# A change to a kernel

A Trainium2 kernel in raw Bass. Each change is traced through the code before it is run; then its result is given, and at the end why.

## The inputs

From the reference program:

~~~python
D_MODEL = 2048
BATCH = 1
SEQ = 256
DEPTH = 1
SB_HEADS = 8
SB_HEAD_DIM = 128
SB_WIDTH = SB_HEADS * SB_HEAD_DIM
Q_BLOCK = 128
S5_WIDTH = 1024
S5_GROUP = 16
S5_GROUPS = S5_WIDTH // S5_GROUP
S5_STATE = 64
ML_HEADS = 4
ML_HEAD_DIM = 256
ML_WIDTH = ML_HEADS * ML_HEAD_DIM
ML_CHUNK = 64
ML_CONV = 4
N_GROUPS = 4
EXPERTS_PER_GROUP = 8
N_EXPERTS = N_GROUPS * EXPERTS_PER_GROUP
TOP_K = 2
EXPERT_FF = 256
EPS = 1e-6
IN_SIZES = (SB_WIDTH, SB_WIDTH, SB_WIDTH,
            S5_WIDTH,
            ML_WIDTH, ML_WIDTH, ML_WIDTH, ML_WIDTH,
            ML_HEADS, ML_HEADS,
            D_MODEL, D_MODEL, D_MODEL)
IN_COLS = sum(IN_SIZES)
HEAD_DIM = 128
BRANCH_WIDTH = D_MODEL // 2
N_BRANCH = 3
PLE_DIM = 256
NORM_EPS = 1e-6
LRU_BLOCK = 64
LRU_BLOCKS = BRANCH_WIDTH // LRU_BLOCK
CONV_WIDTH = 4
LRU_C = 8.0
NSA_HEADS = BRANCH_WIDTH // HEAD_DIM
NSA_KV_HEADS = 2
NSA_GROUP = NSA_HEADS // NSA_KV_HEADS
NSA_KV_WIDTH = NSA_KV_HEADS * HEAD_DIM
CMP_BLOCK = 32
def setup_inputs(seed=0):
    out = dict(first_inputs(seed))
    for name, value in second_inputs(seed + 1).items():
        if name != "x":
            out[name + "_2"] = value
    return out
def setup_inputs(seed=0):
    import zlib
    import numpy as np
    out = dict(_drawn_inputs(seed))
    spreads = {}
    factors = {'norm_mix_g': 8.0,
     'norm_moe_g': 5.444,
     'final_g': 3.04,
     'b_ada': 2.825,
     'ml_conv': 4.292,
     'ml_i_bias': 47.757,
     'ml_f_bias': 3.688,
     's5_lam_re': 64.0,
     's5_lam_im': 63.056,
     's5_log_dt': 64.0,
     's5_b_re': 64.0,
     's5_b_im': 64.0,
     's5_c_re': 64.0,
     's5_c_im': 64.0,
     's5_w_glu': 6.478,
     'moe_b_group': 8.0,
     'moe_b_router': 6.919,
     'ln_gain_2': 3.398,
     'conv_b_2': 2.718,
     'lru_ba_2': 42.013,
     'lru_bx_2': 32.702,
     'cmp_pos_2': 8.0,
     'nsa_q_gain_2': 8.0,
     'nsa_k_gain_2': 8.0,
     'fox_q_gain_2': 8.0,
     'fox_k_gain_2': 8.0,
     'ple_gain_2': 8.0}
    for name, (base, spread) in spreads.items():
        noise = np.random.default_rng([zlib.crc32(name.encode()), seed]).standard_normal(out[name].shape)
        drawn = base * np.exp(spread * noise) if base else spread * noise
        out[name] = jnp.asarray(drawn.astype(out[name].dtype))
    for name, factor in factors.items():
        out[name] = (out[name] * factor).astype(out[name].dtype)
    return out
~~~

## The kernel

This version passes the check below. Parts that the changes do not touch are left out, as marked.

~~~python
import concourse.bass as bass
from concourse import mybir
F32 = mybir.dt.float32
F32R = mybir.dt.float32r
ALU = mybir.AluOpType
ACT = mybir.ActivationFunctionType
AX = mybir.AxisListType.X
ds = bass.ds
P = 128
T = 256
D = 2048
# ... lines 12 to 17 stand in the diff
NEG = -1e30
TWO_PI = 6.283184
SB_SCALE = 128 ** -0.5
ML_SCALE = 256 ** -0.5
N_EXP, N_GRP, PER_GRP = 32, 4, 8
CAP = 32
# ... lines 24 to 30 left out
TEAMS = [tuple(t for t in range(TEAM * q, TEAM * q + TEAM) if t < TILES) for q in TEAM_ORDER]
# ... lines 32 to 84 left out
def build(nc, dr):
# ... lines 86 to 108 left out
    ident = sb("ident", [P, P])
    ones = sb("ones", [P, P])
# ... lines 111 to 144 left out
    merged = sb("merged", [P, DT, T], at=M0)
    ptmp1 = sb("ptmp1", [P, DT, T], at=D0 + 16384)
# ... lines 147 to 154 stand in the diff
    for n, s in [("ph", [P, 4, T]), ("sin", [P, 4, T]), ("cos", [P, 4, T]), ("t1", [P, 2, T]), ("t2", [P, 2, T])]:
        A[n] = ar("A_" + n, s)
    srots = [None, None, sb("A_srot2", [P, 2, T], at=M0), sb("A_srot3", [P, 2, T], at=M0 + 2048)]
# ... lines 158 to 164 stand in the diff
    for n, s in [("y5sg", [P, 2, 2 * T]), ("sg", [P, 2, T])]:
        A[n] = ar("A_" + n, s)
    ar = Area(D0 + 16384, M0)
    B = {}
# ... lines 169 to 176 stand in the diff
    for n in ["li", "lf", "e", "l", "b", "g", "m", "t"]:
        B[n] = ar("B_r" + n, [P, T])
# ... lines 179 to 184 left out
    for n, s in [("bias", [P, 64]), ("L", [P, 2, 64]), ("gmax", [P, 2]), ("eg", [P, 2, 4]), ("gsum", [P, 2]),
# ... lines 186 to 188 left out
                 ("wi", [P, 2, 8]), ("gates", [P, 2, 4, 8]), ("tri", [P, 80]), ("wsq", [P, 2, T]),
# ... lines 190 to 216 left out
    C = {}
# ... lines 218 to 220 left out
        C[n] = ar("C_" + n, s, dt)
# ... lines 222 to 224 left out
    ar = Area(M0, S0)
    for n, s in [("ks", [P, 4, T]), ("vtok", [P, 4, 2, P]), ("q", [P, T]), ("ng", [P, 2, T]), ("lg", [P, 2, T]),
# ... lines 227 to 233 stand in the diff
        C[n] = ar("C_" + n, s)
# ... lines 235 to 241 stand in the diff
        E[n] = ar("E_" + n, s)
    for n in ["f", "e", "l", "c"]:
        E[n] = ar("E_r" + n, [8, T])
# ... lines 245 to 248 left out
    acc = nc.alloc_psum_tensor("acc", [P, 4, 512], F32)
    wk = nc.alloc_psum_tensor("wk", [P, 4, 512], F32)
# ... lines 251 to 287 left out
    sc_done = nc.alloc_semaphore("sc_done")
    zm_ready = nc.alloc_semaphore("zm_ready")
    soft_ready = nc.alloc_semaphore("soft_ready")
    spm_ready = nc.alloc_semaphore("spm_ready")
    cum_done = nc.alloc_semaphore("cum_done")
    arg_ready = nc.alloc_semaphore("arg_ready")
# ... lines 294 to 297 left out
    pv_done = nc.alloc_semaphore("pv_done")
# ... lines 299 to 328 left out
    den_done = nc.alloc_semaphore("den_done")
# ... lines 330 to 334 left out
    bsc_used = nc.alloc_semaphore("bsc_used")
# ... lines 336 to 372 left out
    c_d = nc.alloc_semaphore("c_d")
    c_a = nc.alloc_semaphore("c_a")
    c_p = nc.alloc_semaphore("c_p")
    d_d = nc.alloc_semaphore("d_d")
    d_a = nc.alloc_semaphore("d_a")
# ... lines 378 to 396 left out
    ND_D, ND_A = 18, 6
    D_MX, D_P, D_RQ, D_PT = 5, 10, 12, 4
# ... lines 399 to 404 stand in the diff
        return p % 3 == 2
    def up_bank(p):
# ... lines 407 to 412 left out
    def _(sp):
        for k in range(4):
            sp.dma_start(stage[:, k, :], dr["ada"][k]).then_inc(load[k], 16)
        with sp.Fori(1, ADA_TURNS) as i:
            for k in range(4):
                sp.wait_ge(ada_used, i * 4 + (k - 3))
                sp.dma_start(stage[:, k, :], dr["ada"][i * 4 + k]).then_inc(load[k], 16)
        for k in range(4):
            sp.wait_ge(ada_used, NADA - 3 + k)
            sp.dma_start(stage[:, k, :], dr["sb"][k]).then_inc(load[k], 16)
        with sp.Fori(1, SB_TURNS) as i:
            for k in range(4):
                sp.wait_ge(sb_done, i * 4 + (k - 3))
                sp.dma_start(stage[:, k, :], dr["sb"][i * 4 + k]).then_inc(load[k], 16)
        for k in range(4):
            sp.wait_ge(sb_done, N_SB - 3 + k)
            sp.dma_start(stage[:, k, :], dr["main"][k]).then_inc(load[k], 16)
        def put(k, n):
            sp.wait_ge(hi_ready, n - 3)
# ... lines 432 to 510 left out
    def _(pe):
        def mm(o, w, r, start=True, stop=True):
            return pe.matmul(o, w, r, start=start, stop=stop)
# ... lines 514 to 582 left out
        def gm(o, w, r, start=False, stop=False):
            return pe.matmul(o, w, r, start=start, stop=stop, skip_group_check=True)
# ... lines 585 to 655 left out
        def stage_a(g, s):
            def bu(j):
# ... lines 658 to 662 left out
                rs = slice(32 * j, 32 * j + 32)
# ... lines 664 to 670 left out
                        last = mm(wk[32 * j:32 * j + 32, 3, 0:T], A["cm"][:, j, c, :], srots[j][:, c, :], c == 0, c == 1)
                last.then_inc(cmm_done, 1)
# ... lines 673 to 681 stand in the diff
                last.then_inc(vt_done, 1)
                bu(0)
            if g is not None:
                plain(0, g)
            else:
                pe.wait_ge(yh_ready, 7)
# ... lines 688 to 700 stand in the diff
            if s is not None:
                bu(2)
# ... lines 703 to 727 left out
        def columns():
            pe.wait_ge(row_d, 6)
            for st in range(2):
                last = pe.transpose(wk[:, 0, 4 * st:4 * st + 4], B["g"][0:4, st * P:(st + 1) * P], ident[0:4, 0:4])
            last.then_inc(row_t, 1)
        base_b = BASE["ml"]
        def stage_b(g, s):
            if s is not None:
                if g is not None:
# ... lines 737 to 746 stand in the diff
                pe.wait_ge(evac_done, base_b + s * 8 + 6)
                for st in range(2):
                    for dt in range(2):
                        last = pe.transpose(wk[:, 2, st * T + dt * P:st * T + (dt + 1) * P],
                                            B["v"][:, dt, st * P:(st + 1) * P], ident[:])
                last.then_inc(bvt_done, 1)
            for j in range(8):
                if g is not None:
                    wide(*slot(base_b + j, g, 2), mid=columns if j == 1 and s is None else None)
                elif j < 4:
                    opening("p_ml", j, 6)
# ... lines 758 to 770 stand in the diff
        with pe.Fori(1, 4) as i:
            stage_b(i, i - 1)
# ... lines 773 to 864 left out
        def turn(p):
            rows = CAP * len(TEAMS[p])
# ... lines 867 to 876 left out
        def combine(p):
            rows = CAP * len(TEAMS[p])
# ... lines 879 to 961 left out
        for tt in range(2):
            last = pe.transpose(wk[:, 0, 64 * tt:64 * tt + 24], C["bf"][0:24, tt * P:(tt + 1) * P], ident[0:24, 0:24])
        last.then_inc(c0_p, 1)
        for kv in range(2):
# ... lines 966 to 987 left out
        def compressed():
# ... lines 989 to 992 left out
            for kv in range(2):
                for j in range(2):
                    last = mm(wk[0:16, 3, kv * P:(kv + 1) * P], C["hidc"][:, 2 + j, kv * 16:kv * 16 + 16], C["cw2"][:, 2 + j, :],
                              j == 0, j == 1)
            last.then_inc(c0_p, 1)
        def compressed_sum():
            pe.wait_ge(c0_d, 21)
            mm(wk[:, 0, 0:32], ones[:], C["kvsq"][:, 0, 0:32]).then_inc(c0_p, 1)
        base_c = BASE["nsa"]
        def stage_c(g, s, kv):
            def scores():
                pe.wait_ge(evac_done, base_c + 4 * s + 1)
                if isinstance(s, int) and s == 0:
# ... lines 1006 to 1012 stand in the diff
                for j in range(2):
                    mm(wk[:, 2, j * T:(j + 1) * T], C["wab"][:, j, :], C["uc"][:])
                for tt in range(2):
                    last = mm(wk[:, 3, T + 16 * tt:T + 16 * tt + 16], C["q"][:, tt * P:(tt + 1) * P], C["kcn"][:, kv, :])
                last.then_inc(c_p, 1)
            def sums():
# ... lines 1019 to 1021 left out
                for tt in range(2):
                    last = mm(wk[:, 3, T + 32 + tt:T + 33 + tt], C["qs"][:, tt * P:(tt + 1) * P], ones[:, 0:1])
                last.then_inc(c_p, 1)
# ... lines 1025 to 1032 stand in the diff
            def values():
                pe.wait_ge(c_a, s * NC_A + (1 + C_PT))
                o = wk[:, 3, 0:T]
                for i in range(2):
                    mm(o, C["vtok"][:, 2 * i + kv, 0, :], C["pT"][:, i, 0:T], i == 0, False)
                    pe.matmul(wk[:, 3, P:T], C["vtok"][:, 2 * i + kv, 1, :], C["pT"][:, i, T:T + P], start=False, stop=False,
                              skip_group_check=True)
                mm(o, C["vct"][:, kv, :], C["pcT"][:, :], False, True).then_inc(c_p, 1)
# ... lines 1041 to 1076 left out
        def columns():
            pe.wait_ge(rowf_d, 2)
            for tt in range(2):
                last = pe.transpose(wk[:, 0, 8 * tt:8 * tt + 8], E["c"][:, tt * P:(tt + 1) * P], ident[0:8, 0:8])
            last.then_inc(rowf_t, 1)
        def stage_d(g, s):
            def scores():
                pe.wait_ge(d_d, s * ND_D + D_FIRST)
                mm(wk[:, 2, 0:T], ones[0:8, :], E["rm"][:, :])
                for st in range(2):
# ... lines 1087 to 1098 stand in the diff
                for tt in range(2):
                    mm(wk[:, 1, T + tt:T + tt + 1], E["qks"][:, 0, tt * P:(tt + 1) * P], ones[:, 0:1])
                mm(wk[:, 1, 0:T], ones[:], E["qks"][:, 1, :]).then_inc(d_p, 1)
            def values():
                pe.wait_ge(d_a, s * ND_A + (2 + D_PT))
                mm(wk[:, 3, 0:P], E["vtok"][:, 0, :], E["pT"][:, 0:P])
                mm(wk[:, 3, P:T], E["vtok"][:, 0, :], E["pT"][:, P:T], True, False)
                mm(wk[:, 3, P:T], E["vtok"][:, 1, :], E["pT"][:, T:T + P], False, True).then_inc(d_p, 1 if g is not None else 2)
# ... lines 1107 to 1156 left out
    def _(act):
        def fn(o, i, f, **kw):
            return act.activation(o, i, f, **kw)
# ... lines 1160 to 1171 left out
        def to(o, k, f=ACT.Identity, cols=1, **kw):
# ... lines 1173 to 1211 left out
        sp = A["s5p"]
# ... lines 1213 to 1435 left out
        def rows_out(p):
            rows = CAP * len(TEAMS[p])
# ... lines 1438 to 1460 left out
        def silu(p):
            rows = CAP * len(TEAMS[p])
# ... lines 1463 to 1524 left out
        fn(C["sp4"][:, 8:16], C["sp4"][:, 8:16], ACT.Ln, bias=col("one")).then_inc(c0_a, 1)
        for kv in range(2):
            for c in range(4):
# ... lines 1528 to 1530 left out
                if c == 3:
                    for ct in range(2):
                        cs = slice(ct * P, (ct + 1) * P)
                        fn(hid_rows[:, kv, cs], wk[0:32, 1 - kv, cs], ACT.Silu).then_inc(evac_done, 1)
# ... lines 1535 to 1541 left out
        def stage_c(g, s, kv):
            if s is not None:
                act.wait_ge(c_p, s * 5 + 3)
                fn(C["ri"][:, 0, :], wk[:, 2, 0:T], ACT.Sigmoid, bias=col("lru_ba", s)).then_inc(c_a, 1)
                fn(C["ri"][:, 1, :], wk[:, 2, T:2 * T], ACT.Sigmoid, bias=col("lru_bx", s)).then_inc(c_a, 1)
                act.wait_ge(c_a, s * NC_A + 2)
                fn(C["th"][:], C["ri"][:, 0, :], ACT.Tanh,
                   scale=C["sp4"][:, s:s + 1] if isinstance(s, int) else C["sp4"][:, ds(s, 1)]).then_inc(c_a, 1)
                if g is not None:
# ... lines 1551 to 1557 stand in the diff
                fn(C["av"][:], C["ri"][:, 0, :], ACT.Exp,
                   scale=C["sp4"][:, 16 + s:17 + s] if isinstance(s, int) else C["sp4"][:, ds(s + 16, 1)]).then_inc(c_a, 1)
            if g is not None:
                k, q = slot(base_c, g)
                b0 = col("b2", g * 4 + B2["nsa"])
                def evac_q():
                    fn(C["q"][:], acc[:, k, 0:T], ACT.Identity, bias=b0)
                    fn(C["qs"][:], acc[:, k, 0:T], ACT.Square, bias=b0).then_inc(evac_done, 1)
                step(k, q, evac_q)
            def root():
                fn(C["rq"][:], C["rq"][:], ACT.Sqrt).then_inc(c_a, 1)
            if s is not None:
# ... lines 1570 to 1574 left out
                fn(C["pT"][:], wk[:, 0:2, 0:384], ACT.Copy).then_inc(c_a, 1)
                fn(C["pcT"][:], wk[0:16, 0:2, 384:512], ACT.Copy).then_inc(c_a, 1)
            if g is not None:
                k, q = slot(base_c + 1, g)
                b = col("b2", g * 4 + (B2["nsa"] + 1))
                def evac():
                    fn(C["ng"][:, 0, :], acc[:, k, 0:T], ACT.Identity, bias=b)
                    fn(C["ng"][:, 1, :], acc[:, k, 0:T], ACT.Sigmoid, bias=b).then_inc(evac_done, 1)
# ... lines 1583 to 1592 left out
                def evac():
                    fn(C["lg"][:, 0, :], acc[:, k, 0:T], ACT.Identity, bias=b3)
                    fn(C["lg"][:, 1, :], acc[:, k, 0:T], ACT.Sigmoid, bias=b3).then_inc(evac_done, 1)
# ... lines 1596 to 1609 left out
        act.dma_start(E["mask"][:], dr["mask_neg"]).then_inc(constE_in, 16)
        fn(E["e"][:], foxf[0:8, :], ACT.Abs).then_inc(rowf_a, 1)
        act.wait_ge(rowf_a, 1)
        fn(E["e"][:], E["e"][:], ACT.Exp, scale=-1.0).then_inc(rowf_a, 1)
        act.wait_ge(rowf_a, 2)
        fn(E["l"][:], E["e"][:], ACT.Ln, bias=vec[0:8, VC["one"]:VC["one"] + 1]).then_inc(rowf_a, 1)
        base_d = BASE["fox"]
        def stage_d(g, s):
            if s is not None:
                act.wait_ge(d_p, s * 5 + 2)
# ... lines 1620 to 1626 stand in the diff
                    fn(E["pT"][:], wk[:, 1, 0:384], ACT.Copy).then_inc(d_a, 1 if g is not None else 3)
                if g is not None:
                    k, q = slot(base_d + j, g)
                    b = col("b2", g * 4 + (B2["fox"] + j))
                    def evac():
                        fn(E["qk"][:, j, :], acc[:, k, 0:T], ACT.Identity, bias=b)
                        fn(E["qks"][:, j, :], acc[:, k, 0:T], ACT.Square, bias=b).then_inc(evac_done, 1)
                    step(k, q, evac)
            if g is not None:
                act.wait_ge(d_d, 3 if s is None else s * ND_D + (D_FIRST + D_RQ))
                fn(E["rk"][:], E["rk"][:], ACT.Sqrt).then_inc(d_a, 1)
                fn(E["rq"][:], E["rq"][:], ACT.Sqrt).then_inc(d_a, 1)
                k, q = slot(base_d + 2, g)
                step(k, q, to(E["v"][:], k, bias=col("b2", g * 4 + (B2["fox"] + 2))))
                k, q = slot(base_d + 3, g)
                b = col("b2", g * 4 + (B2["fox"] + 3))
                def evac():
                    fn(E["fg"][:, 0, :], acc[:, k, 0:T], ACT.Identity, bias=b)
                    fn(E["fg"][:, 1, :], acc[:, k, 0:T], ACT.Sigmoid, bias=b).then_inc(evac_done, 1)
                step(k, q, evac)
        heads(act, stage_d)
        act.wait_ge(d_d, 8 * ND_D + D_FIRST)
# ... lines 1649 to 1679 left out
    def _(dve):
        def tt(o, a, b, op):
            return dve.tensor_tensor(o, a, b, op)
        def ts(o, a, s1, op0, s2=None, op1=None):
            return dve.tensor_scalar(o, a, s1, s2, op0, op1) if op1 else dve.tensor_scalar(o, a, s1, None, op0)
        def stt(o, a, s, b, op0, op1):
            return dve.scalar_tensor_tensor(out=o, in0=a, scalar=s, in1=b, op0=op0, op1=op1)
        def cp(o, a):
            return dve.tensor_copy(o, a)
        def red(o, a, op):
            return dve.tensor_reduce(o, a, AX, op)
# ... lines 1691 to 1702 left out
        MUL, ADD, SUB, MAX, MIN = ALU.mult, ALU.add, ALU.subtract, ALU.max, ALU.min
# ... lines 1704 to 1792 left out
        stt(a1[:], mod[:, 16:32], 1.0, vec[:, VC["g_mix"]:VC["g_mix"] + 16], ADD, MUL).then_inc(mod_ready, 1)
# ... lines 1794 to 1797 left out
        def tables(s):
# ... lines 1799 to 1801 left out
            tt(A["ph"][:], A["iota"][:].unsqueeze(1).to_broadcast(b3), phase, MUL).then_inc(tab_step, 1)
# ... lines 1803 to 1805 left out
            stt(A["sin"][:], A["sin"][:], -MAGIC, A["ph"][:], ADD, SUB).then_inc(tab_step, 1)
# ... lines 1807 to 1809 left out
            stt(A["cos"][:], A["cos"][:], -MAGIC, A["ph"][:], ADD, SUB).then_inc(tab_step, 1)
            dve.wait_ge(tab_step, done.next())
            ts(A["cos"][:], A["cos"][:], -0.25, MAX, 0.75, MIN).then_inc(frac_ready, 1)
        def stage_a(g, s):
            if s is None:
                tables(0)
                return
# ... lines 1817 to 1823 stand in the diff
            cr = A["craw"][:].rearrange("p j c h -> p j (c h)")
            tt(A["c1"][:].rearrange("p j c h -> p j (c h)"), cr, bc(12), MUL)
            tt(A["c2"][:].rearrange("p j c h -> p j (c h)"), cr, bc(13), MUL).then_inc(vo_ch, 1)
            dve.wait_ge(vo_ch, done.next())
            tt(A["cm"][:, :, 0, :], A["c1"][:, :, 0, :], A["c2"][:, :, 1, :], SUB)
            stt(A["cm"][:, :, 1, :], A["c2"][:, :, 0, :], -1.0, A["c1"][:, :, 1, :], MUL, SUB).then_inc(cm_ready, 1)
            dve.wait_ge(sb_evac, s * 4 + 8)
            ts(A["du"][:], A["u"][:], vcol("s5_d", s), MUL).then_inc(du_ready, 1)
            def rotate(j):
# ... lines 1833 to 1845 left out
                tt(A["vr"][:, 1, :], A["t1"][:, 1, :], A["t2"][:, 0, :], SUB).then_inc(vo_ch, 1)
                dve.wait_ge(vo_ch, done.next())
                r = s5[:, 3, ds(s * 4 + j, 1)].to_broadcast([P, T])
# ... lines 1849 to 1854 left out
                tt(srots[j][:, 0, :], A["t1"][:, 0, :], A["t2"][:, 1, :], SUB)
                tt(srots[j][:, 1, :], A["t2"][:, 0, :], A["t1"][:, 1, :], ADD).then_inc(srot_ready, 1)
            rotate(0)
            dve.wait_ge(zm_ready, s + 1)
            dve.wait_ge(soft_ready, s + 1)
            stt(A["sp"][:], A["zm"][:], 0.0, A["soft"][:], MAX, ADD).then_inc(vo_ch, 1)
            dve.wait_ge(vo_ch, done.next())
# ... lines 1862 to 1868 stand in the diff
            rotate(3)
            dve.wait_ge(yh_ready, s + 1)
            tt(yl[:, s, :], wk[:, 0, 0:T], yh[:, s, :].bitcast(F32), SUB).then_inc(yl_ready, 1)
            dve.wait_ge(cmm_done, s + 1)
            tt(A["y5"][:, s, :], wk[:, 3, 0:T], A["du"][:], ADD).then_inc(y5_ready, 1)
# ... lines 1874 to 1878 left out
        def side_sum(name, t):
            for n in side_halves(name, t):
# ... lines 1881 to 1889 left out
                else:
                    dve.wait_ge(side_used, n - 1)
                    stt(o, src, c, o, MUL, ADD).then_inc(side_used, 1)
        def scale2():
            dve.wait_ge(mod_ready, 5)
            stt(a2[:], mod[:, 64:80], 1.0, vec[:, VC["g_moe"]:VC["g_moe"] + 16], ADD, MUL).then_inc(mod_ready, 1)
# ... lines 1896 to 1955 left out
        stt(B["lf"][r4, :], B["lf"][r4, :], 0.0, B["l"][r4, :], MIN, SUB).then_inc(row_d, 1)
# ... lines 1957 to 1959 left out
        tt(B["g"][r4, :], B["li"][r4, :], B["b"][r4, :], SUB).then_inc(row_d, 1)
        dve.wait_ge(row_d, done.next())
        dve.tensor_tensor_scan(B["m"][r4, :], one_row(4), B["g"][r4, :], 0.0, MUL, MAX).then_inc(row_d, 1)
        dve.wait_ge(row_d, done.next())
        ts(B["rows"][r4, 0, :], B["m"][r4, :], -1.0, MUL).then_inc(row_d, 1)
        dve.wait_ge(row_d, done.next())
        stt(B["rows"][r4, 1, :], B["b"][r4, :], -1.0, B["m"][r4, :], MUL, SUB).then_inc(row_d, 1)
        dve.wait_ge(row_d, done.next())
        dve.wait_ge(row_t, 1)
        cp(B["gcol"][:], wk[:, 0, 0:8]).then_inc(row_done, 1)
# ... lines 1970 to 1975 left out
        def stage_b(g, s):
            if s is not None:
# ... lines 1978 to 1989 stand in the diff
                n = base_b + j
                dve.wait_ge(evac_done, n + 1 + g * 8)
# ... lines 1992 to 1995 left out
                for tap in range(1, 4):
                    dve.wait_ge(vb_conv, g * 12 + (j * 3 + tap))
                    stt(B["cv"][:, j, :], B["raw"][:, j, tap:tap + T], w(tap), B["cv"][:, j, :], MUL, ADD).then_inc(vb_conv if tap < 3 else conv_ready, 1)
            if g is not None:
                conv(0)
            if s is not None:
                dve.wait_ge(den_done, s + 1)
                ts(B["ad"][:], wk[:, 2, 0:T], -1.0, MUL).then_inc(vb_ch, 1)
                dve.wait_ge(vb_ch, done.next())
                tt(B["ad"][:], wk[:, 2, 0:T], B["ad"][:], MAX).then_inc(vb_ch, 1)
                dve.wait_ge(vb_ch, done.next())
                dve.wait_ge(emt_ready, s + 1)
                tt(B["ad"][:], B["ad"][:], B["emt"][:], MAX).then_inc(vb_ch, 1)
                dve.wait_ge(vb_ch, done.next())
                dve.reciprocal(B["rec"][:], B["ad"][:]).then_inc(vb_ch, 1)
                dve.wait_ge(vb_ch, done.next())
                dve.wait_ge(num_done, s + 1)
                tt(B["y"][:], wk[:, 3, :].rearrange("p (c t) -> p c t", c=2), B["rec"][:].unsqueeze(1).to_broadcast([P, 2, T]), MUL).then_inc(vb_ch, 1)
# ... lines 2014 to 2036 left out
        def add_squares(t):
            dve.wait_ge(sq_done, t + 1)
            if t:
                dve.wait_ge(vo_d, t)
                ins = tt(rms_red[:], rms_red[:], wsq[:, t % 2, :], ADD)
            else:
                ins = cp(rms_red[:], wsq[:, 0, :])
# ... lines 2044 to 2058 left out
        L = R["L"]
# ... lines 2060 to 2063 left out
        for h in range(2):
            ins = stt(L[:, h, :], acc[:, k, h * 64:(h + 1) * 64], rinv[:, h:h + 1], R["bias"][:], MUL, ADD)
# ... lines 2066 to 2072 left out
        def rank(dst, a, b, v, n, tri):
# ... lines 2074 to 2079 left out
            for h in range(2):
                ins = tt(b[:, h], b[:, h], tri, MUL)
# ... lines 2082 to 2115 left out
        for h in range(2):
            ins = tt(R["gates"][:, h], R["oh"][:, h].unsqueeze(2).to_broadcast([P, 4, 8]),
# ... lines 2118 to 2121 left out
        for h in range(2):
            ins = tt(R["pick"][:, h], R["oh"][:, h].unsqueeze(2).to_broadcast([P, 4, 8]),
# ... lines 2124 to 2163 left out
        def pick_rows(g):
# ... lines 2165 to 2171 left out
            for h in range(2):
                for a in range(3):
                    q = TEAM_ORDER[3 * g + a]
                    dve.wait_ge(pick_half, 6 * g + 3 * h + a + 1)
                    ins = stt(pick_at[:, h, a * P:(a + 1) * P], R["iota"][:, 0:P], R["off"][:, 1, h, q:q + 1],
# ... lines 2177 to 2186 left out
        def collect(p):
            dve.wait_ge(comb_used, 8 * p)
            for i in range(8):
                dve.wait_ge(comb_done, 8 * p + i + 1)
                for j in range(2):
                    t = 2 * i + j
                    ins = stt(x[:, t, :], wk[:, i % 4, j * T:(j + 1) * T], mod[:, 80 + t:81 + t], x[:, t, :], MUL, ADD)
# ... lines 2194 to 2214 left out
        def hidden(p):
            rows = CAP * len(TEAMS[p])
# ... lines 2217 to 2220 left out
        def turned(p):
            rows = CAP * len(TEAMS[p])
# ... lines 2223 to 2329 left out
        ts(C["ks"][:], C["ks"][:], vcol("nsa_q"), MUL).then_inc(c0_d, 1)
# ... lines 2331 to 2337 left out
        def stage_c(g, s):
            def variance():
                ts(C["rq"][:], wk[:, 3, T + 32:T + 34], 1.0 / (P * SB_SCALE ** 2), MUL, EPS / SB_SCALE ** 2, ADD).then_inc(c_d, 1)
            if s is None:
# ... lines 2342 to 2344 left out
                dve.reciprocal(C["rq"][:], C["rq"][:]).then_inc(c_d, 1)
# ... lines 2346 to 2352 left out
            for tap in range(1, 4):
                stt(C["uc"][:], C["raw"][:, tap:tap + T], w(tap), C["uc"][:], MUL, ADD).then_inc(c_d, 1)
                dve.wait_ge(c_d, done.next())
            assert done.n == C_UC
# ... lines 2357 to 2363 stand in the diff
            for tt_ in range(2):
                ins = stt(C["zc"][:, tt_, :], wk[:, 3, T + 16 * tt_:T + 16 * tt_ + 16], C["rq"][:, tt_:tt_ + 1], C["mcmp"][:, tt_, :], MUL, ADD)
# ... lines 2366 to 2372 stand in the diff
            dve.wait_ge(c_d, done.next())
            ts(C["mx"][:, 0:6], C["mx"][:, 0:6], NEG / 10, MAX, -1.0, MUL).then_inc(c_d, 1)
# ... lines 2375 to 2377 left out
            ts(C["th"][:], C["th"][:], 1e-30, MAX).then_inc(c_d, 1)
# ... lines 2379 to 2387 left out
            ts(C["sm"][:, 0:6], C["sm"][:, 0:6], 1e-30, MAX).then_inc(c_d, 1)
            dve.wait_ge(c_d, done.next())
            dve.reciprocal(C["sm"][:, 0:6], C["sm"][:, 0:6]).then_inc(c_d, 1)
            dve.wait_ge(c_d, done.next())
            o = C["sm"][:, 0:6].rearrange("p (a t) -> p t a", t=2)
# ... lines 2393 to 2399 stand in the diff
                ins = ts(C["zc"][:, j, :], C["zc"][:, j, :], C["sm"][:, j:j + 1], MUL)
            ins.then_inc(c_d, 1 if g is not None else 2)
# ... lines 2402 to 2408 left out
            stt(C["drv"][:], C["av"][:], 1.0, C["sqv"][:], ADD, MUL).then_inc(c_d, 1)
# ... lines 2410 to 2419 left out
            tt(yl[:, s, :], C["hs"][:], yh[:, s, :].bitcast(F32), SUB).then_inc(c_d, 1 if g is not None else 2)
            done.next()
            done.next()
            if g is not None:
                dve.reciprocal(C["rq"][:], C["rq"][:]).then_inc(c_d, 1)
# ... lines 2425 to 2442 left out
        cp(E["ccol"][:], wk[:, 0, 0:16].rearrange("p (a b) -> p a b", a=2)).then_inc(rowf_d, 1)
# ... lines 2444 to 2448 left out
        def stage_d(g, s):
            def row():
                ts(E["rm"][:], E["c"][:], ident[0:8, ds(g, 1)] if not isinstance(g, int) else ident[0:8, g:g + 1], MUL, -1.0, MUL).then_inc(d_d, 1)
            def variances():
                ts(E["rk"][:], wk[:, 1, 0:T], 1.0 / P, MUL, EPS, ADD).then_inc(d_d, 1)
                ts(E["rq"][:], wk[:, 1, T:T + 2], 1.0 / (P * SB_SCALE ** 2), MUL, EPS / SB_SCALE ** 2, ADD).then_inc(d_d, 1)
            def scales(n):
                dve.reciprocal(E["rk"][:], E["rk"][:]).then_inc(d_d, 1)
                dve.reciprocal(E["rq"][:], E["rq"][:]).then_inc(d_d, 1)
                dve.wait_ge(d_d, n)
                stt(E["qk"][:, 1, :], E["qk"][:, 1, :], E["gain"][:, 0:1], E["rk"][:], MUL, MUL).then_inc(d_d, 1)
            if s is None:
# ... lines 2461 to 2463 left out
                dve.wait_ge(d_a, 2)
                scales(5)
                dve.wait_ge(d_d, D_FIRST)
                return
# ... lines 2468 to 2482 stand in the diff
            assert done.n == D_MX
            if g is not None:
# ... lines 2485 to 2487 left out
            tt(E["o"][:], E["fg"][:, 0, :], E["fg"][:, 1, :], MUL).then_inc(d_d, 1)
            done.next()
            dve.wait_ge(d_a, s * ND_A + (2 + 3))
            ts(E["sm"][:], E["sm"][:], 1e-30, MAX).then_inc(d_d, 1)
            dve.wait_ge(d_d, done.next())
# ... lines 2493 to 2499 stand in the diff
            if g is not None:
                dve.wait_ge(d_p, s * 5 + 6)
# ... lines 2502 to 2507 left out
            tt(E["o"][:], wk[:, 3, 0:T], E["o"][:], MUL).then_inc(d_d, 1)
            dve.wait_ge(d_d, done.next())
            cp(yh[:, s, :], E["o"][:]).then_inc(d_d, 1)
            dve.wait_ge(d_d, done.next())
            tt(yl[:, s, :], E["o"][:], yh[:, s, :].bitcast(F32), SUB).then_inc(d_d, 1 if g is not None else 4)
            done.next()
            if g is not None:
                dve.wait_ge(d_a, s * ND_A + (2 + 6))
# ... lines 2516 to 2518 left out
            dve.wait_ge(d_d, last)
# ... lines 2520 to 2523 left out
        tt(G["pl"][:], G["po"][:], G["ph"][:].bitcast(F32), SUB).then_inc(y_split, 1)
# ... lines 2525 to 2546 left out
def _layout(i):
# ... lines 2548 to 2556 left out
        for to, frm, n in parts:
# ... lines 2558 to 2593 left out
    for kv in range(2):
# ... lines 2595 to 2602 left out
    def v(name, val, rows=slice(None)):
# ... lines 2604 to 2646 left out
    a["pos"] = np.ascontiguousarray(i["cmp_pos_2"][0].transpose(2, 0, 1))
    a["cmp_w2"] = np.ascontiguousarray(i["cmp_w2_2"][0].reshape(4, P, P).transpose(1, 0, 2))
    chan = lambda m, n: np.ascontiguousarray(m.T.reshape(n, P, T).transpose(1, 0, 2))
    a["x"] = chan(i["x"][0], DT)
    a["p"] = chan(i["p_2"][0, 0], 2)
    r = np.arange(P)
    key = (np.arange(2)[None, :] * P + r[:, None])[:, :, None]
    tok = np.arange(T)[None, None, :]
    a["ident"] = np.eye(P, dtype=f)
# ... lines 2656 to 2663 stand in the diff
    a["group_row"] = np.tile(TEAM * CAP * np.arange(len(TEAMS), dtype=f), (P, 1))
    blk = np.arange(16)[None, None, :]
    a["mask_cmp"] = np.where((blk < N_CMP) & (16 * blk + 31 <= key), 0, NEG).astype(f)
    lower = lambda n: (np.arange(n)[None, :] < np.arange(n)[:, None]).astype(f).ravel()
    a["tri_small"] = np.tile(np.concatenate([lower(8), lower(4)]), (P, 1))
    return a
def kernel(**inputs):
    import numpy as np
    import concourse.bacc as bacc
    from concourse.bass_utils import run_bass_kernel_spmd as run
    arrays = _layout({k: np.asarray(v) for k, v in inputs.items()})
# ... lines 2675 to 2681 left out
~~~

## The check

Each version is built for the chip and then run in the instruction-level simulator with its race detector on. The run must end, and the outputs must be finite and agree with the reference within bounds. A version can fail by a data race, a semaphore race, a deadlock, NaN or inf, wrong values, a read of memory that it has not written, or a refusal by the build. The simulator fills memory that was never written with NaN and refuses most reads of bytes that still belong to an earlier tile.

## Change 1, to the kernel above

~~~diff
--- before.py
+++ after.py
@@ -12,6 +12,7 @@
 DT = D // P
 W = 1024
 WT = W // P
+TRI = T + P
 CH = 16 * P
 EPS = 1e-6
 MAGIC = 1.5 * 2.0 ** 23
@@ -147,8 +148,8 @@
     ptmp2 = sb("ptmp2", [P, DT, T], at=S0)
     ar = Area(D0 + 16384, M0)
     A = {}
-    for n, s in [("q", [P, T]), ("k", [P, T]), ("v", [P, T]), ("u", [P, T]), ("soft", [P, 2, T]),
-                 ("zm", [P, 2, T]), ("sp", [P, 2, T]), ("w", [P, 2, T]), ("vtok", [P, 2, P]), ("du", [P, T]),
+    for n, s in [("q", [P, T]), ("k", [P, T]), ("v", [P, T]), ("u", [P, T]), ("soft", [P, TRI]),
+                 ("zm", [P, TRI]), ("sp", [P, TRI]), ("w", [P, TRI]), ("vtok", [P, 2, P]), ("du", [P, T]),
                  ("bcur", [P, 2, P]), ("tri", [P, P])]:
         A[n] = ar("A_" + n, s)
     ar = Area(M0, S0)
@@ -158,7 +159,7 @@
     ar = Area(S0, END)
     for n, s in [("y5", [P, WT, T]), ("vr", [P, 2, T]), ("sc", [P, 2, T]), ("srot", [P, 2, 2, T]),
                  ("craw", [P, 4, 2, 32]), ("cm", [P, 4, 2, 32]), ("c1", [P, 4, 2, 32]), ("c2", [P, 4, 2, 32]),
-                 ("mask", [P, 2, T]), ("iota", [P, T]), ("s5p", [P, 14, 32])]:
+                 ("mask", [P, TRI]), ("iota", [P, T]), ("s5p", [P, 14, 32])]:
         A[n] = ar("A_" + n, s)
     srots[0], srots[1] = A["srot"][:, 0], A["srot"][:, 1]
     ar = Area(S0 + 8192, S0 + 8192 + 6144)
@@ -169,8 +170,8 @@
     for n, s in [("raw", [P, 4, T + 4]), ("cv", [P, 4, T]), ("v", [P, 2, T]), ("so", [P, 2, T]), ("vtok", [P, 2, T])]:
         B[n] = ar("B_" + n, s)
     ar = Area(S0, END)
-    for n, s in [("qk", [P, 4, T]), ("dm", [P, 2, T]), ("st", [P, 2, T]), ("stm", [P, 2, T]), ("emt", [P, T]), ("ad", [P, T]),
-                 ("rec", [P, T]), ("y", [P, 2, T]), ("rm", [P, 2, T]), ("rows", [P, 2, T]), ("mask", [P, 2, T]),
+    for n, s in [("qk", [P, 4, T]), ("dm", [P, TRI]), ("st", [P, TRI]), ("stm", [P, TRI]), ("emt", [P, T]), ("ad", [P, T]),
+                 ("rec", [P, T]), ("y", [P, 2, T]), ("rm", [P, 2, T]), ("rows", [P, 2, T]), ("mask", [P, TRI]),
                  ("gcol", [P, 8]), ("sg", [P, 2, T])]:
         B[n] = ar("B_" + n, s)
     ar = Area(D0 + 16384, M0)
@@ -227,7 +228,7 @@
                  ("qs", [P, T])]:
         C[n] = ar("C_" + n, s)
     ar = Area(S0, END)
-    for n, s in [("z", [P, 4, T]), ("pT", [P, 2, 384]), ("pcT", [16, T]), ("mask", [P, 2, T]), ("mcmp", [P, 2, 16]), ("zc", [P, 2, 16]),
+    for n, s in [("z", [P, 2, TRI]), ("gap", [P, T]), ("pT", [P, 2, 384]), ("pcT", [16, T]), ("mask", [P, 2, T]), ("mcmp", [P, 2, 16]), ("zc", [P, 2, 16]),
                  ("mx", [P, 8]), ("sm", [P, 8]), ("gt", [P, 2, 24]), ("kcn", [P, 2, 16]), ("vct", [16, 2, P]),
                  ("wab", [P, 2, P]), ("raw", [P, T + 4]), ("uc", [P, T]), ("ri", [P, 2, T]), ("th", [P, T]), ("sqv", [P, T]),
                  ("ru", [P, T]), ("av", [P, T]), ("drv", [P, T]), ("hs", [P, T]), ("o", [P, T]), ("sp4", [P, 24]), ("rq", [P, 2])]:
@@ -235,7 +236,7 @@
     ar = Area(D0 + 16384, M0)
     E = {}
     for n, s in [("qk", [P, 2, T]), ("qks", [P, 2, T]), ("v", [P, T]), ("fg", [P, 2, T]), ("rk", [P, T]), ("vtok", [P, 2, P]),
-                 ("z", [P, 2, T]), ("cb", [P, 2, T]), ("o", [P, T])]:
+                 ("z", [P, TRI]), ("cb", [P, TRI]), ("o", [P, T])]:
         E[n] = ar("E_" + n, s)
     ar = Area(S0, END)
     for n, s in [("pT", [P, 384]), ("mask", [P, 2, T]), ("mx", [P, 2]), ("sm", [P, 2]), ("ccol", [P, 2, 8]), ("rm", [8, T]), ("rq", [P, 2]), ("gain", [P, 1])]:
@@ -399,6 +400,8 @@
     D_FIRST = 6
     def over_buf(a):
         return over_lo[:, a, :] if a < 2 else over_hi[:, a - 2, :]
+    def below(tt):
+        return slice(0, P) if tt == 0 else slice(P, TRI)
     def xt_bank(i):
         return (BASE["router"] + 1 + i % 3) % 4
     def over(p):
@@ -673,9 +676,8 @@
             if s is not None:
                 pe.wait_ge(sb_evac, s * 4 + 7)
                 pe.wait_ge(yl_ready, s + 1)
-                for st in range(2):
-                    last = mm(wk[:, 0, st * T:(st + 1) * T], A["k"][:, st * P:(st + 1) * P], A["q"][:])
-                last.then_inc(sc_done, 1)
+                mm(wk[:, 0, 0:T], A["k"][:, 0:P], A["q"][:])
+                mm(wk[:, 0, T:TRI], A["k"][:, P:T], A["q"][:, P:T]).then_inc(sc_done, 1)
                 pe.wait_ge(y5_ready, s + 1)
                 for st in range(2):
                     last = pe.transpose(wk[:, 3, T + st * P:T + (st + 1) * P], A["v"][:, st * P:(st + 1) * P], ident[:])
@@ -688,13 +690,13 @@
                 opening("p_sb", 0, 7)
             def sums():
                 pe.wait_ge(spm_ready, s + 1)
-                mm(wk[:, 1, 0:T], A["tri"][:], A["sp"][:, 0, :], True, False)
-                mm(wk[:, 1, 0:T], ones[:], A["sp"][:, 1, :], False, True)
-                mm(wk[:, 1, T:2 * T], A["tri"][:], A["sp"][:, 1, :]).then_inc(cum_done, 1)
+                gm(wk[:, 1, 0:T], A["tri"][:], A["sp"][:, 0:T], True)
+                gm(wk[:, 1, P:T], ones[:], A["sp"][:, T:TRI], stop=True)
+                mm(wk[:, 1, T:TRI], A["tri"][:], A["sp"][:, T:TRI]).then_inc(cum_done, 1)
             def values():
                 pe.wait_ge(wm_ready, s + 1)
-                mm(wk[:, 0, 0:T], A["vtok"][:, 0, :], A["w"][:, 0, :], True, False)
-                mm(wk[:, 0, 0:T], A["vtok"][:, 1, :], A["w"][:, 1, :], False, True).then_inc(pv_done, 1)
+                gm(wk[:, 0, 0:T], A["vtok"][:, 0, :], A["w"][:, 0:T], True)
+                gm(wk[:, 0, P:T], A["vtok"][:, 1, :], A["w"][:, T:TRI], stop=True).then_inc(pv_done, 1)
             if s is not None:
                 bu(1)
             beside_plain(1, g, s, sums)
@@ -737,10 +739,9 @@
                     spin_in(10, base_b, g, 2)
                 pe.wait_ge(qk_ready, s * 4 + 4)
                 pe.wait_ge(bsc_used, s + 1)
-                for st in range(2):
+                for o, st in ((wk[:, 0, 0:T], 0), (wk[:, 0, T:TRI], P)):
                     for dt in range(2):
-                        last = mm(wk[:, 0, st * T:(st + 1) * T], B["qk"][:, 2 + dt, st * P:(st + 1) * P],
-                                  B["qk"][:, dt, :], dt == 0, dt == 1)
+                        last = mm(o, B["qk"][:, 2 + dt, st:st + P], B["qk"][:, dt, st:T], dt == 0, dt == 1)
                 last.then_inc(bsc_done, 1)
                 pe.wait_ge(rm_ready, s + 1)
                 mm(wk[:, 1, :], ones[0:4, :], B["rm"][0:4, :, :]).then_inc(bc_done, 1)
@@ -758,13 +759,12 @@
                 if j == 1 and s is not None:
                     pe.wait_ge(stm_ready, s + 1)
                     pe.wait_ge(bvtok_ready, s + 1)
-                    for st in range(2):
-                        last = mm(wk[:, 2, 0:T], ones[:], B["stm"][:, st, :], st == 0, st == 1)
-                    last.then_inc(den_done, 1)
+                    gm(wk[:, 2, 0:T], ones[:], B["stm"][:, 0:T], True)
+                    gm(wk[:, 2, P:T], ones[:], B["stm"][:, T:TRI], stop=True).then_inc(den_done, 1)
                     for dt in range(2):
-                        for st in range(2):
-                            last = mm(wk[:, 3, dt * T:(dt + 1) * T], B["vtok"][:, st, dt * P:(dt + 1) * P],
-                                      B["stm"][:, st, :], st == 0, st == 1)
+                        v = B["vtok"][:, :, dt * P:(dt + 1) * P]
+                        gm(wk[:, 3, dt * T:(dt + 1) * T], v[:, 0, :], B["stm"][:, 0:T], True)
+                        last = gm(wk[:, 3, dt * T + P:(dt + 1) * T], v[:, 1, :], B["stm"][:, T:TRI], stop=True)
                     last.then_inc(num_done, 1)
         stage_b(0, None)
         pe.wait_ge(row_done, 1)
@@ -1006,7 +1006,7 @@
                     pe.wait_ge(c0_d, C0_D)
                 for i in range(2):
                     for tt in range(2):
-                        last = mm(wk[:, i, tt * T:(tt + 1) * T], C["q"][:, tt * P:(tt + 1) * P], C["ks"][:, 2 * i + kv, :])
+                        last = mm(wk[:, i, below(tt)], C["q"][:, tt * P:(tt + 1) * P], C["ks"][:, 2 * i + kv, 0:(tt + 1) * P])
                 last.then_inc(c_p, 1)
                 pe.wait_ge(wab_in, s * 16 + 16)
                 pe.wait_ge(c_d, s * NC_D + (C_FIRST + C_UC))
@@ -1025,8 +1025,8 @@
             def probs():
                 pe.wait_ge(c_d, s * NC_D + (C_FIRST + C_P))
                 for i in range(2):
-                    for st, tt in ((0, 0), (0, 1), (1, 1)):
-                        pe.transpose(wk[:, i, (st + tt) * P:(st + tt + 1) * P], C["z"][:, 2 * i + tt, st * P:(st + 1) * P], ident[:])
+                    for b in range(3):
+                        pe.transpose(wk[:, i, b * P:(b + 1) * P], C["z"][:, i, b * P:(b + 1) * P], ident[:])
                 for tt in range(2):
                     last = pe.transpose(wk[0:16, tt, 384:512], C["zc"][:, tt, :], ident[:])
                 last.then_inc(c_p, 1 if g is not None else 2)
@@ -1087,12 +1087,12 @@
                     last = pe.transpose(wk[:, 3, T + st * P:T + (st + 1) * P], E["v"][:, st * P:(st + 1) * P], ident[:])
                 last.then_inc(d_p, 1)
                 for tt in range(2):
-                    last = mm(wk[:, 0, tt * T:(tt + 1) * T], E["qk"][:, 0, tt * P:(tt + 1) * P], E["qk"][:, 1, :])
+                    last = mm(wk[:, 0, below(tt)], E["qk"][:, 0, tt * P:(tt + 1) * P], E["qk"][:, 1, 0:(tt + 1) * P])
                 last.then_inc(d_p, 1)
             def probs():
                 pe.wait_ge(d_d, s * ND_D + (D_FIRST + D_P))
-                for st, tt in ((0, 0), (0, 1), (1, 1)):
-                    last = pe.transpose(wk[:, 1, (st + tt) * P:(st + tt + 1) * P], E["z"][:, tt, st * P:(st + 1) * P], ident[:])
+                for b in range(3):
+                    last = pe.transpose(wk[:, 1, b * P:(b + 1) * P], E["z"][:, b * P:(b + 1) * P], ident[:])
                 last.then_inc(d_p, 1)
             def sums():
                 pe.wait_ge(evac_done, base_d + 4 * g + 2)
@@ -1551,7 +1551,8 @@
                     act.dma_start(C["wab"][:], dr["lru_w"][g]).then_inc(wab_in, 16)
                 act.wait_ge(c_d, s * NC_D + (C_FIRST + C_MX))
                 for j in range(4):
-                    fn(C["z"][:, j, :], C["z"][:, j, :], ACT.Exp, bias=C["mx"][:, 2 + j:3 + j],
+                    z = C["z"][:, j // 2, below(j % 2)]
+                    fn(z, z, ACT.Exp, bias=C["mx"][:, 2 + j:3 + j],
                        accum_out=C["sm"][:, 2 + j:3 + j]).then_inc(c_a, 1)
                 for j in range(2):
                     fn(C["zc"][:, j, :], C["zc"][:, j, :], ACT.Exp, bias=C["mx"][:, j:j + 1], accum_out=C["sm"][:, j:j + 1]).then_inc(c_a, 1)
@@ -1620,7 +1621,8 @@
                 fn(E["vtok"][:], wk[:, 3, T:2 * T], ACT.Copy).then_inc(d_a, 1)
                 act.wait_ge(d_d, s * ND_D + (D_FIRST + D_MX))
                 for j in range(2):
-                    fn(E["z"][:, j, :], E["z"][:, j, :], ACT.Exp, bias=E["mx"][:, j:j + 1], accum_out=E["sm"][:, j:j + 1]).then_inc(d_a, 1)
+                    z = E["z"][:, below(j)]
+                    fn(z, z, ACT.Exp, bias=E["mx"][:, j:j + 1], accum_out=E["sm"][:, j:j + 1]).then_inc(d_a, 1)
             for j in range(2):
                 if j and s is not None:
                     act.wait_ge(d_p, s * 5 + 4)
@@ -1817,7 +1819,7 @@
             i32 = lambda n, k=4: s5[:, n, ds(s * 4, k)]
             done = Count(A_N, s)
             dve.wait_ge(sc_done, s + 1)
-            stt(A["zm"][:], wk[:, 0, :], SB_SCALE, A["mask"][:], MUL, MUL).then_inc(zm_ready, 1)
+            stt(A["zm"][:], wk[:, 0, 0:TRI], SB_SCALE, A["mask"][:], MUL, MUL).then_inc(zm_ready, 1)
             dve.wait_ge(s5_in, s * 32 + 32)
             b4 = [P, 4, 2, 32]
             bc = lambda n: i32(n).unsqueeze(2).to_broadcast([P, 4, 64])
@@ -1862,7 +1864,7 @@
             tt(A["sp"][:], A["sp"][:], A["mask"][:], MUL).then_inc(spm_ready, 1)
             rotate(1)
             dve.wait_ge(cum_done, s + 1)
-            tt(A["w"][:], A["zm"][:], wk[:, 1, :].rearrange("p (c t) -> p c t", c=2), SUB).then_inc(arg_ready, 1)
+            tt(A["w"][:], A["zm"][:], wk[:, 1, 0:TRI], SUB).then_inc(arg_ready, 1)
             rotate(2)
             dve.wait_ge(w_ready, s + 1)
             tt(A["w"][:], A["w"][:], A["mask"][:], MUL).then_inc(wm_ready, 1)
@@ -1978,12 +1980,12 @@
                 done = Count(B_N, s)
                 ts(B["rm"][r4, :, :], B["rows"][r4, :, :], ident[0:4, ds(s, 1)], MUL).then_inc(rm_ready, 1)
                 dve.wait_ge(bc_done, s + 1)
-                for st in range(2):
-                    ins = ts(B["dm"][:, st, :], wk[:, 1, 0:T], B["gcol"][:, ds(s + 4 * st, 1)], ADD, 0.0, MIN)
+                for st, o, t in ((0, B["dm"][:, 0:T], 0), (1, B["dm"][:, T:TRI], P)):
+                    ins = ts(o, wk[:, 1, t:T], B["gcol"][:, ds(s + 4 * st, 1)], ADD, 0.0, MIN)
                 ins.then_inc(dm_arg, 1)
                 dve.wait_ge(dm_ready, s + 1)
                 dve.wait_ge(bsc_done, s + 1)
-                stt(B["st"][:], wk[:, 0, :].rearrange("p (c t) -> p c t", c=2), ML_SCALE, B["dm"][:], MUL, MUL).then_inc(bsc_used, 1)
+                stt(B["st"][:], wk[:, 0, 0:TRI], ML_SCALE, B["dm"][:], MUL, MUL).then_inc(bsc_used, 1)
                 dve.wait_ge(bsc_used, s + 2)
                 tt(B["stm"][:], B["st"][:], B["mask"][:], MUL).then_inc(stm_ready, 1)
             def conv(j):
@@ -2357,7 +2359,8 @@
             dve.wait_ge(c_p, s * 5 + 2)
             for i in range(2):
                 for tt_ in range(2):
-                    ins = stt(C["z"][:, 2 * i + tt_, :], wk[:, i, tt_ * T:(tt_ + 1) * T], C["rq"][:, tt_:tt_ + 1], C["mask"][:, tt_, :], MUL, ADD)
+                    ins = stt(C["z"][:, i, below(tt_)], wk[:, i, below(tt_)], C["rq"][:, tt_:tt_ + 1],
+                              C["mask"][:, tt_, 0:(tt_ + 1) * P], MUL, ADD)
             ins.then_inc(c_d, 1)
             at_z = done.next()
             dve.wait_ge(c_p, s * 5 + 3)
@@ -2366,7 +2369,8 @@
             ins.then_inc(c_d, 1)
             at_zc = done.next()
             dve.wait_ge(c_d, at_z)
-            red(C["mx"][:, 2:6], C["z"][:], MAX).then_inc(c_d, 1)
+            red(C["mx"][:, 2:6:2], C["z"][:, :, below(0)], MAX)
+            red(C["mx"][:, 3:6:2], C["z"][:, :, below(1)], MAX).then_inc(c_d, 1)
             done.next()
             dve.wait_ge(c_d, at_zc)
             red(C["mx"][:, 0:2], C["zc"][:], MAX).then_inc(c_d, 1)
@@ -2393,7 +2397,8 @@
             tt(o, o, C["gt"][:, :, ds(s * 3, 3)], MUL).then_inc(c_d, 1)
             dve.wait_ge(c_d, done.next())
             for j in range(4):
-                ins = ts(C["z"][:, j, :], C["z"][:, j, :], C["sm"][:, 2 + j:3 + j], MUL)
+                z = C["z"][:, j // 2, below(j % 2)]
+                ins = ts(z, z, C["sm"][:, 2 + j:3 + j], MUL)
             ins.then_inc(c_d, 1)
             done.next()
             for j in range(2):
@@ -2468,15 +2473,17 @@
             done = Count(ND_D, s, D_FIRST)
             dve.wait_ge(d_p, s * 5 + 2)
             for j in range(2):
-                stt(E["cb"][:, j, :], wk[:, 2, 0:T], E["ccol"][:, j, ds(s, 1)], E["mask"][:, j, :], ADD, ADD).then_inc(d_d, 1)
+                ks = slice(0, (j + 1) * P)
+                stt(E["cb"][:, below(j)], wk[:, 2, ks], E["ccol"][:, j, ds(s, 1)], E["mask"][:, j, ks], ADD, ADD).then_inc(d_d, 1)
                 at_cb = done.next()
             dve.wait_ge(d_d, at_cb)
             dve.wait_ge(d_p, s * 5 + 3)
             for j in range(2):
-                ins = stt(E["z"][:, j, :], wk[:, 0, j * T:(j + 1) * T], E["rq"][:, j:j + 1], E["cb"][:, j, :], MUL, ADD)
+                ins = stt(E["z"][:, below(j)], wk[:, 0, below(j)], E["rq"][:, j:j + 1], E["cb"][:, below(j)], MUL, ADD)
             ins.then_inc(d_d, 1)
             dve.wait_ge(d_d, done.next())
-            red(E["mx"][:], E["z"][:], MAX).then_inc(d_d, 1)
+            red(E["mx"][:, 0:1], E["z"][:, below(0)], MAX)
+            red(E["mx"][:, 1:2], E["z"][:, below(1)], MAX).then_inc(d_d, 1)
             dve.wait_ge(d_d, done.next())
             ts(E["mx"][:], E["mx"][:], -1.0, MUL).then_inc(d_d, 1 if g is not None else 2)
             done.next()
@@ -2493,7 +2500,7 @@
             dve.reciprocal(E["sm"][:], E["sm"][:]).then_inc(d_d, 1)
             dve.wait_ge(d_d, done.next())
             for j in range(2):
-                ins = ts(E["z"][:, j, :], E["z"][:, j, :], E["sm"][:, j:j + 1], MUL)
+                ins = ts(E["z"][:, below(j)], E["z"][:, below(j)], E["sm"][:, j:j + 1], MUL)
             ins.then_inc(d_d, 1 if g is not None else 3)
             done.next()
             assert done.n == D_P
@@ -2656,8 +2663,9 @@
     a["ones"] = np.ones((P, P), f)
     a["tri"] = (r[:, None] >= r[None, :]).astype(f)
     a["iota"] = np.tile(np.arange(T, dtype=f), (P, 1))
-    a["mask_strict"] = (key < tok).astype(f)
-    a["mask_incl"] = (key <= tok).astype(f)
+    later = lambda m: np.ascontiguousarray(np.concatenate([m[:, 0, :], m[:, 1, P:]], -1).astype(f))
+    a["mask_strict"] = later(key < tok)
+    a["mask_incl"] = later(key <= tok)
     a["mask_neg"] = np.where(tok <= key, 0, NEG).astype(f)
     a["tri_below"] = (r[:, None] < r[None, :]).astype(f)
     a["expert_row"] = np.tile(CAP * np.arange(N_EXP, dtype=f), (P, 1))
~~~

### Trace

**1. Hunks in order.**
- `TRI = T + P` = 384.
- A: `soft`, `zm`, `sp`, `w`, `mask` go from 2048 to 1536 bytes; later A tiles move down.
- B: `dm`, `st`, `stm`, `mask` shrink likewise.
- C: `z` becomes [P,2,384] followed by `gap` [P,T].
- E: `z`, `cb` shrink.
- `below(tt)` gives 0:128 or 128:384.
- PE stage_a: scores (bank 0), sums (bank 1), values (bank 0).
- PE stage_b: scores (bank 0), denominator (bank 2), numerator (bank 3).
- PE stage_c and stage_d: scores and transposes, banks 0 and 1.
- ACT: Exp on slices of `z` in C and E.
- DVE: `zm`, `w`, `dm`, `st`, C and E `z`, `cb`, maxima and scaling.
- Host: two masks become [P,384].

**2. Names.** `TRI` is module level. `below` sits beside `over_buf` in the builder, ahead of the engine functions. `gm` is defined in the PE function before `stage_a`, with `skip_group_check=True`. The names resolve.

**3. Stage A meaning.** Partitions are keys, columns are queries. Columns 0:256 hold keys 0..127 against all queries; columns 256:384 hold keys 128..255 against queries 128..255, from `A["k"][:, P:T], A["q"][:, P:T]`. The dropped block has key >= 128 and query < 128, where `key < tok` is false, so it was zero. The host `later` concatenates `m[:, 0, :]` (256) and `m[:, 1, P:]` (128), which is the same order. `zm` reads `wk[:, 0, 0:TRI]`, all written by the two matmuls. The second carries `sc_done`; MATMULs complete in program order by the Trainium skill's TensorE page, so one increment covers both.

**4. Stage A accumulation.** Does the half-width second matmul add correctly? The first `gm(wk[:, 1, 0:T], ..., True)` clears the bank's bits and sets columns 0..255. The second, start False on 128..255, finds them set and adds. Then `mm(wk[:, 1, T:TRI], ...)` has start True: by the Trainium skill's PSUM page it clears bits over the bank but not data, so columns 0..255 keep their sums and nothing accumulates there afterward. Columns 0..127 receive no stop flag; the same page says `last_mm` behaves as 0x0. The group calls use the skip flag. `w` reads exactly 0:384. `values` follows the same pattern in bank 0.

**5. Stage A chain.** `zm`, `soft`, `sp`, `w`, `mask` are all flat 384. The ACT lines between them are left out. The waits `zm_ready`, `soft_ready`, `spm_ready`, `cum_done`, `arg_ready`, `wm_ready` retain one increment per head.

**6. Stage B scores.** For st=P the stationary is `B["qk"][:, 2 + dt, 128:256]` and the moving operand 128:256, into 256:384. dt 0 starts and dt 1 stops; the first group ends before the second clears bits. For `dm`, (0, 0:256, t=0) reads 256 broadcast columns, and (1, 256:384, t=P) reads `wk[:, 1, 128:256]`, 128 against 128. The gcol index remains s+4*st with st 0 or 1. `st` multiplies 384 by 384. `bsc_used` still waits for s+2, consistent with its seed from elsewhere.

**7. Stage B sums.** Denominator: 0:256, then 128:256 added, stop True and `den_done` on the latter. Numerator dt=0 fills 0:256; dt=1 starts at 256:512 and clears bits of a finished sum. Its second matmul adds at 384:512. The operand `v[:, 1, :]` is [P,128], the moving one 128 wide. `num_done` sits on the last. Both counts per head hold.

**8. Stage C.** Here partitions are queries. tt=0: N=128 keys 0:128 into 0:128. tt=1: N=256 into 128:384. Only key > query is dropped, which `mask_neg` set to -1e30. For i=0,1 the DVE reads those columns and writes `C["z"][:, i, below]`. Transpose blocks b=0,1,2 are (tt0,st0), (tt1,st0), (tt1,st1), the order the old `(st + tt) * P` gave, so `values` needs no change. Columns 384:512 remain for `pcT`.

**9. C maxima.** `mx[:, 2:6:2]` is columns 2,4 for tt=0 and `3:6:2` is 3,5 for tt=1. ACT's j uses z[j//2, below(j%2)] with bias column 2+j: j=0→2, 1→3, 2→4, 3→5. These match, as do the scaling and `accum_out`. Does the first `red`, with no increment, leave a reader unordered? VectorE is a strict FIFO by the Trainium skill's PSUM page, with a pipeline flush after each op by its VectorE page; the second's increment follows, and the two outputs are disjoint. The flush warning concerns a next-op read without a semaphore, and the next reader does wait on `c_d`. The odd slice 3:6:2 has two elements under Python slicing. `c_d` gains still one count.

**10. C space.** Old z is 4*256*4 = 4096 bytes; new 3072 + 1024 = 4096, so nothing after it moves.

**11. Stage D.** `cb` for j=0 reads 128 keys, for j=1 256, each with its own increment as before. `z` and `cb` share `below(j)`. Two `red` ops write columns 0 and 1, one increment, so `assert done.n == D_MX` is unaffected. Exp and normalisation cover 0:384 in two pieces. The transposes read 0:384, all written.

**12. Moved tiles.** Offsets from S0. A: `y5` 0–8192, `vr`, `sc` to 12288, `srot` to 16384, `craw` to 17408, `cm` to 18432, `c1` to 19456. B old `rows` 17408–19456 and `mask` 19456–21504; new `rm` 13824–15872, `rows` 15872–17920, `mask` 17920–19456. Can B's mask load now hit the end of `cm`, which PE reads for `cmm_done`? The load's line and wait are left out, so this stays undecided. `rm` now overlaps the last 512 bytes of the phase's `sg` (12288–14336), but `rm` is first written by DVE in stage B with s=0, after `row_done`. `rows` is written after scans needing the ML gates.

**13. Moved tiles in the other area.** From D0+16384, A now ends at 13824 (`tri` 13312–13824, `bcur` 12288–13312). B's `so` 10304–12352 and `vtok` 12352–14400 lie over them; B's row tiles begin at 14400, clear of A. `vtok` is written after transposes queued behind PE's last `A["tri"]` read. Both positions of A's `tri` are inside `ptmp1`'s 16384 bytes. E's rows move down 1024 bytes; the C tiles there are left out.

**14. Forecast.** Values, counts, bits and shapes close. The riskiest access is the half-width accumulation, closed by `gm(wk[:, 1, 0:T], ..., True)` setting the bits of 128..255 first. The remaining doubt is a moved tile (B `mask` over `cm`) whose load wait is unseen, which would be a race. The printed lines point to a pass.

Verdict before the run: it passes the check (chance of passing: 80 in 100).

### Result

The version passed the check. It also gave the right result on a Trainium2 chip.

## Why change 1 passed

A near version read memory that it had not written, or went out of bounds:

~~~text
RuntimeError: Attempt to read data for sbuf tensor C_mask_229 (id: 186) accessed memory that's potentially conflicting with
  - C_vrl_218 (line 97, 
~~~

From that version to this one:

~~~diff
--- before.py
+++ after.py
@@ -229,5 +229,5 @@
         C[n] = ar("C_" + n, s)
     ar = Area(S0, END)
-    for n, s in [("z", [P, 2, TRI]), ("pT", [P, 2, 384]), ("pcT", [16, T]), ("mask", [P, 2, T]), ("mcmp", [P, 2, 16]), ("zc", [P, 2, 16]),
+    for n, s in [("z", [P, 2, TRI]), ("gap", [P, T]), ("pT", [P, 2, 384]), ("pcT", [16, T]), ("mask", [P, 2, T]), ("mcmp", [P, 2, 16]), ("zc", [P, 2, 16]),
                  ("mx", [P, 8]), ("sm", [P, 8]), ("gt", [P, 2, 24]), ("kcn", [P, 2, 16]), ("vct", [16, 2, P]),
                  ("wab", [P, 2, P]), ("raw", [P, T + 4]), ("uc", [P, T]), ("ri", [P, 2, T]), ("th", [P, T]), ("sqv", [P, T]),
~~~

The easiest place to break was the S0 layout of phase C. Dropping one of the four 128 by 128 causal blocks shrinks `C["z"]` from `[P, 4, T]`, 4096 bytes, to `[P, 2, TRI]`, 3072 bytes. Every tile after it comes from the same running `Area`, so it would slide down 1024 bytes.

`("gap", [P, T])` puts those 1024 bytes back. `pT` stays at 4096–7168 from S0, `pcT` at 7168–8192 and `mask` at 8192–10240.

The near version differs only by lacking `gap`. There `mask` lies at 7168–9216, and the run stopped on a read of `C_mask` that potentially conflicts with `C_vrl`. `C_vrl`'s placement is not printed; likely it occupies bytes that the mask slid onto. The rule, from the message and the code: tiles placed by hand at fixed areas may share bytes only when their uses do not meet, so a resize must be checked against every alias.

The arithmetic is sound too. The dropped blocks were masked to zero or -1e30. In the half-width sums the first `gm(..., True)` covers columns 0..255, so the second adds on columns 128..255, by the Trainium skill's PSUM page.

The simulator run passed, and the version also gave the right result on a Trainium2 chip.

The trace in hindsight. The forecast was right. Step 10 decided it: 3072 + 1024 = 4096, so nothing after `gap` moves. It did not name what a shift would hit, and step 14 called the half-width accumulation the riskiest access instead.

Step 13 is false in "E's rows move down 1024 bytes". The rows `f`, `e`, `l`, `c` come from `Area(S0, END)`, whose E list has no resized tile, so they move 0 bytes. In the other area `cb` moves down 512 bytes and `o` 1024. Step 13 is also false in "B's row tiles begin at 14400, clear of A": a new `Area(D0 + 16384, M0)` stands before them, so the eight tiles take bytes 0–8192 of that area, over A's `q` to `sp`.

Step 12 left open B's `mask` at 17920–19456 over `cm`, which ends at 18432. The check found no race there; the load's wait remains unprinted. Step 5 leaned on left-out ACT lines, and step 13 left other C tiles open.

To carry over. When a tile shrinks in a hand-placed running area, recompute the offset of every later tile and compare it with tiles of other areas that share those bytes; padding of exactly the saved size keeps the old layout.
